# A change to a kernel

A Trainium2 kernel in raw Bass. Each change is traced through the code before it is run; then its result is given, and at the end why.

## The inputs

From the reference program:

~~~python
D_MODEL = 1024
BATCH = 1
SEQ = 512
DEPTH = 2
DEC_BATCH = 8
DEC_SEQ = 1
PAST_LEN = 2048
PAGE_SIZE = 128
N_MIXERS = 2
N_GMLP = (DEPTH + 1) // 2
N_ATT = DEPTH // 2
CHUNK = 128
GMLP_WIDTH = 2 * D_MODEL
GMLP_GROUPS = 8
GMLP_GROUP_DIM = GMLP_WIDTH // GMLP_GROUPS
N_HEADS = 16
HEAD_DIM = D_MODEL // N_HEADS
N_KV_HEADS = 4
GROUP = N_HEADS // N_KV_HEADS
IDX_HEADS = 8
IDX_DIM = 64
TOPK_MAX = 256
Q_BLOCK = 128
ROPE_THETA = 10000.0
IDX_SCALE = (IDX_DIM ** -0.5) * (IDX_HEADS ** -0.5)
ATT_SIZES = (N_HEADS * HEAD_DIM, N_KV_HEADS * HEAD_DIM, N_KV_HEADS * HEAD_DIM,
             IDX_HEADS * IDX_DIM, IDX_DIM, IDX_HEADS)
ATT_PROJ = sum(ATT_SIZES)
PEER_HEADS = 8
N_KEYS = 128
N_EXPERTS = N_KEYS * N_KEYS
PEER_TOPK = 16
PEER_KEY_DIM = 256
PEER_HALF = PEER_KEY_DIM // 2
PEER_BLOCK = 128
EPS = 1e-6
kernel_name = "gmlp_dsa_peer_hybrid_step"
~~~

The reference program's inputs, by name, type and shape:

~~~text
x_prompt: float32 [1, 512, 1024]
x_sample: float32 [8, 1, 1024]
cache_k: float32 [1, 160, 128, 4, 64]
cache_v: float32 [1, 160, 128, 4, 64]
cache_idx_k: float32 [1, 160, 128, 64]
page_table: int32 [8, 16]
norm_mix_g: float32 [2, 1024]
norm_ffn_g: float32 [2, 1024]
gmlp_w_in: float32 [1, 1024, 4096]
gmlp_v_g: float32 [1, 2048]
gmlp_w_s: float32 [1, 8, 128, 128]
gmlp_b_s: float32 [1, 8, 128]
gmlp_w_out: float32 [1, 2048, 1024]
att_w_in: float32 [1, 1024, 2120]
att_q_norm_g: float32 [1, 64]
att_k_norm_g: float32 [1, 64]
att_idx_k_norm_g: float32 [1, 64]
att_w_out: float32 [1, 1024, 1024]
peer_w_q: float32 [2, 1024, 2048]
peer_sub_k1: float32 [2, 128, 128]
peer_sub_k2: float32 [2, 128, 128]
peer_u: float32 [2, 16384, 1024]
peer_v: float32 [2, 16384, 1024]
~~~

## The kernel

This version passes the check below. Parts that the changes do not touch are left out, as marked.

~~~python
import math
from contextlib import ExitStack
import numpy as np
import concourse.bass as bass
from concourse import mybir
F32 = mybir.dt.float32
F32R = mybir.dt.float32r
BF16 = mybir.dt.bfloat16
U32 = mybir.dt.uint32
I32 = mybir.dt.int32
ALU = mybir.AluOpType
ACT = mybir.ActivationFunctionType
AX = mybir.AxisListType.X
P = 128
D = 1024
KC = D // P
TP, TS = 512, 8
T = TP + TS
HT = T // 2
NB = 5
BLOCK = [(b * P, P) for b in range(4)] + [(TP, TS)]
# ... lines 22 to 25 left out
NHEAD, NKV, HD, IH = 16, 4, 64, 8
PH, NK, TOPK = 8, 128, 16
# ... lines 28 to 36 stand in the diff
          ("att", 20), ("ao", 8), ("q1", HTN), ("s1", NK), ("y1", NK)]
BASE = {}
N_SLABS = 0
for _name, _n in PHASES:
    BASE[_name] = N_SLABS
    N_SLABS += _n
LEN = dict(PHASES)
DVE_TILES = {}
_t = 0
for _name, _n in PHASES:
    DVE_TILES[_name] = _t
# ... lines 48 to 52 left out
        self.at = 0
    def up(self, by=1):
        self.at = self.at + by
        return by
# ... lines 57 to 73 left out
def build(nc, a, outs, layers=2):
    LAST_L = layers - 1
    stop_slab = N_SLABS if layers == 2 else BASE["att"]
    es = ExitStack()
    with es:
        def sem(name):
            return es.enter_context(nc.semaphore(name))
        START = 16512
        def at(name, shape, dt, offset):
            assert offset + int(np.prod(shape[1:])) * mybir.dt.size(dt) <= 212800, (name, offset)
            return nc.alloc_sbuf_tensor_at(name, shape, dt, offset=START + offset)
        place = [0]
        def sb(name, shape, dt=F32):
            t = at(name, shape, dt, place[0])
            place[0] += (int(np.prod(shape[1:])) * mybir.dt.size(dt) + 31) // 32 * 32
            return t
        x = sb("x", [P, KC, T])
        h_at = place[0]
        h_hi = sb("h_hi", [P, KC, T], F32R)
        h_lo = sb("h_lo", [P, KC, T], F32R)
# ... lines 94 to 96 left out
        w_lo = [sb(f"w_lo{r}", [P, KC, P], F32R) for r in range(2)]
        ident = sb("ident", [P, P])
        ones = sb("ones", [P, P])
        gains = sb("gains", [P, 4, KC])
# ... lines 101 to 106 stand in the diff
        rms = sb("rms", [P, T])
        rstd = sb("rstd", [P, T])
        top = place[0]
        def region(start=None):
            p = [top if start is None else start]
            def take(name, shape, dt=F32):
                t = at(name, shape, dt, p[0])
                p[0] += (int(np.prod(shape[1:])) * mybir.dt.size(dt) + 31) // 32 * 32
                take.end = p[0]
                return t
            take.end = p[0]
            return take
        take = region()
# ... lines 120 to 138 left out
        take = region()
# ... lines 140 to 150 left out
        topv = take("topv", [P, PH, TOPK])
        topd = take("topd", [P, PH, TOPK])
        topp = take("topp", [P, PH, TOPK], U32)
        row = take("row", [P, 2, PH, TOPK], U32)
# ... lines 155 to 162 stand in the diff
        topvS = take("topvS", [P, 1, TOPK])
        topdS = take("topdS", [P, 1, TOPK])
        toppS = take("toppS", [P, 1, TOPK], U32)
        rowS = take("rowS", [P, 2, 1, TOPK], U32)
# ... lines 167 to 169 left out
        expert = take("expert", [P, TOPK], U32)
# ... lines 171 to 186 stand in the diff
        workS = at("workS", [P, 2, P], F32, rms_at + 1024)
        cworkS = at("cworkS", [P, 1, TOPK * TOPK], F32, rms_at + 1024)
# ... lines 189 to 201 stand in the diff
        qi_at = take.end
# ... lines 203 to 234 left out
        take = region(max(after_tiles, again_take.end))
# ... lines 236 to 269 left out
        tied = at("tied", [P, SK], F32, h_at)
# ... lines 271 to 278 stand in the diff
        loaded, x_loaded = sem("loaded"), sem("x_loaded")
# ... lines 280 to 289 left out
        dve_step, act_step = sem("dve_step"), sem("act_step")
        gate_exp_in, gate_exp_done = sem("gate_exp_in"), sem("gate_exp_done")
        route_done, routeT_done = sem("route_done"), sem("routeT_done")
        slotT_done, hot_done, gate_mm = sem("slotT_done"), sem("hot_done"), sem("gate_mm")
        gate_taken = sem("gate_taken")
        gate_stored = [sem(f"gate_stored{r}") for r in range(2)]
        act_stored = [sem(f"act_stored{r}") for r in range(2)]
        group_loaded = [sem(f"group_loaded{r}") for r in range(2)]
        y_mult, y_hi_done, y_lo_done = sem("y_mult"), sem("y_hi_done"), sem("y_lo_done")
        qS_done, s_sc_done, s_sc_taken = sem("qS_done"), sem("s_sc_done"), sem("s_sc_taken")
        h_rows_done, h_rows_taken = sem("h_rows_done"), sem("h_rows_taken")
        s_gate_in, s_gate_done, expert_done = sem("s_gate_in"), sem("s_gate_done"), sem("expert_done")
# ... lines 302 to 307 stand in the diff
        rms_h_done, rope_done = sem("rms_h_done"), sem("rope_done")
# ... lines 309 to 327 left out
                "k": lambda j: kT2[:, j, :], "v": lambda j: vA[:, j, :], "q": lambda j: qA[:, j, :]}
# ... lines 329 to 335 stand in the diff
            def load(n, r):
                sp.dma_start(raw[r][:], a["slabs"][n].rearrange("p (c m) -> p c m", c=KC)).then_inc(
                    raw_loaded[r], 16)
            sp.dma_start(x[:], a["xT"]).then_inc(x_loaded, 16)
            for r in range(4):
                load(r, r)
            def next_load(q, r):
                sp.wait_ge(hi_done, q * 4 + (r - 3))
                sp.wait_ge(lo_done, q * 4 + (r - 3))
# ... lines 345 to 349 left out
            def peer_loads(l, last):
                q0 = BASE[f"s{l}"] // 4
                H0 = l * 2 * NG
                done = [0]
                def step(q, r):
                    next_load(q + (q0 + 1), r)
                    n = q * 4 + r
                    sp.wait_ge(acc_free_act, n + (l * NK + 3))
                    sp.dma_start(act_d[l][n], gelu[:, r % 2, :]).then_inc(act_stored[r % 2], 16)
                def steps(count):
                    with sp.Fori(done[0] // 4, (done[0] + count) // 4, 1) as q:
                        for r in range(4):
                            step(q, r)
                    done[0] += count
                def store_gates(chunk, cpar, taken):
# ... lines 365 to 379 stand in the diff
                return sp.value_load(table[0:1, bass.ds(b * PAGES + u * UNIT + j, 1)], min_val=0, max_val=NPOOL - 1)
            loads(4, BASE["s0"] + 4)
            peer_loads(0, min(stop_slab, BASE["ao"] + 4))
            if layers == 2:
                sp.wait_ge(att_loaded, 16 * N_ATT)
                with sp.Fori(0, NU, 1) as u:
                    for b in range(0, TS, 2):
                        sp.wait_ge(unit_used, u * TS + (b + 1))
                        for j in range(UNIT):
                            sp.dma_start(unit[b % 4][:, j, :], a["ck"][bass.ds(page(b, u, j), 1)].squeeze(0)).then_inc(
# ... lines 390 to 399 left out
        def _(pe):
            def slab(n, r, par, m_hi, m_lo, start=True, stop=True, free=None, made=None):
# ... lines 402 to 414 left out
                last.then_inc(slab_done, 1)
            def dense(n, r, par, m_hi, m_lo, free, made=None):
                pe.wait_ge(hi_done, n + 1)
                pe.wait_ge(lo_done, n + 1)
# ... lines 419 to 425 stand in the diff
            def norm(k):
# ... lines 427 to 490 left out
            def linear(phase, k=None):
                def steps(i, made=None):
                    for r in range(4):
                        slab(i + (BASE[phase] + r), r % 2, r % 2, hh, hl,
                             free=(acc_free_dve, i + (DVE_TILES[phase] + r + 1)), made=made if r == 0 else None)
# ... lines 496 to 499 left out
            def peer(l):
                base = BASE[f"s{l}"]
                done = [0]
                def s_slab(i, k):
                    dense(i + (base + k), k % 2, k % 2, hh, hl, free=(acc_free_act, i + (ACT_TILES[f"s{l}"] + k + 1)))
                def s_only(count):
                    with pe.Fori(done[0], done[0] + count, 2) as i:
                        s_slab(i, 0)
                        s_slab(i, 1)
                    done[0] += count
                def gates(half, par):
                    pe.wait_ge(hot_done, half + 1)
# ... lines 512 to 518 left out
                H0 = l * 2 * NG
                pe.wait_ge(acc_free_dve, DVE_TILES[f"q{l}"] + HTN + 2)
# ... lines 521 to 531 stand in the diff
                    if b == 3:
# ... lines 533 to 539 stand in the diff
                        pe.wait_ge(gate_taken, 2 * (H0 + b * P // HG) + 2)
                        pe.wait_ge(slotT_done, B)
                    for j in range(4):
                        for k in range(4):
                            ht = 4 * j + k
                            last = pe.matmul(misc[0:w, j, k * P:(k + 1) * P], qT[:, ht, t0:t0 + w],
                                             subk[:, 2 * l + ht % 2, :], start=True, stop=True)
                        last.then_inc(score_done, 1)
                    if b == 0:
                        pe.wait_ge(s_sc_taken, l + 1)
# ... lines 550 to 564 stand in the diff
                def y_group(j, par):
                    for c in range(GRP):
                        m_hi = lambda k: y_hi[par][:, k, :]
                        m_lo = lambda k: y_lo[par][:, k, :]
                        if c == 0:
# ... lines 570 to 578 stand in the diff
                n_rot = [0]
                D0 = DVE_TILES["att"]
# ... lines 581 to 620 left out
                for k in range(STEPS):
# ... lines 622 to 630 left out
                    for half in range(2):
                        rows = slice(half * HD, (half + 1) * HD)
# ... lines 633 to 757 left out
        def _(act):
# ... lines 759 to 767 left out
            def ahead(q, r, last=False):
                if not last:
                    split(q + 1 if r == 3 else q, (r + 1) % 4)
            def norm(k, x_ready):
# ... lines 772 to 777 left out
                for c in range(KC):
                    act.wait_ge(hf_done, k * KC + c + 1)
                    act.activation(h_hi[:, c, :], sq[:, c, :], ACT.Copy).then_inc(h_hi_done, 1)
            act.dma_start(ones[:], a["ones"]).then_inc(x_loaded, 16)
            act.dma_start(gains[:], a["gains"]).then_inc(x_loaded, 16)
            act.dma_start(ident[:], a["ident"]).then_inc(loaded, 16)
            act.dma_start(iota[:], a["iota"]).then_inc(loaded, 16)
            act.dma_start(vgain[:], a["vgain"].partition_broadcast(P)).then_inc(loaded, 16)
            act.dma_start(mbias[:].rearrange("p g t -> p (g t)"), a["mbias"].partition_broadcast(P)).then_inc(loaded, 16)
            act.dma_start(wsT[:], a["wsT"]).then_inc(loaded, 16)
            act.dma_start(wdiag[:], a["wdiag"]).then_inc(loaded, 16)
            act.dma_start(subk[:, 0:2, :], a["subk"][:, 0:2, :]).then_inc(subk_loaded, 16)
            act.dma_start(subk[:, 2:4, :], a["subk"][:, 2:4, :]).then_inc(subk_loaded, 16)
# ... lines 791 to 796 stand in the diff
            def v_steps(q, first):
                for r in range(4):
                    ahead(q, r)
# ... lines 800 to 836 left out
            def plain(phase, last=False):
                q0 = BASE[phase] // 4
                with act.Fori(q0, q0 + LEN[phase] // 4, 1) as q:
                    for r in range(4):
                        ahead(q, r)
# ... lines 842 to 844 left out
            def peer(l):
                q0 = BASE[f"s{l}"] // 4
                B0 = BASE[f"s{l}"]
                done = [0]
                H0 = l * 2 * NG
                def s_step(q, r):
                    ahead(q + q0, r)
                    n = q * 4 + r
# ... lines 853 to 859 stand in the diff
                            s_step(q, r)
                    done[0] += count
                def take_gates(half, cpar, hpar, w=HG):
                    for q in range(2):
                        act.wait_ge(gate_mm, half * 2 + q + 1)
                        t0 = hpar * HG + q * 4
                        act.activation(gout[cpar][:, :, t0:t0 + 4].rearrange("p i t -> p t i"),
                                       misc[:, q, :].rearrange("p (t i) -> p t i", t=4),
                                       ACT.Copy).then_inc(gate_taken, 1)
                J = NK // GRP
                W0 = l * NK
                def load_group(j, par):
                    act.dma_start(abuf[par][:], act_d[l][bass.ds(j * GRP, GRP)].rearrange("i p t -> p i t")).then_inc(
                        group_loaded[par], 16)
                    act.dma_start(gbuf[par][:], gate_d[l][:, :, bass.ds(j * GRP, GRP), :].rearrange(
# ... lines 875 to 888 stand in the diff
                    for j in range(4):
                        act.wait_ge(score_done, 4 * B + j + 1)
                        act.activation(sc[0:w, 4 * j:4 * j + 4, :].rearrange("p k i -> p (k i)"),
# ... lines 892 to 898 stand in the diff
                        act.activation(dot_act[0:SR], dot[0:SR], ACT.Gelu_apprx_tanh).then_inc(dot_act_done, 1)
                    s_only(8)
                    if b == 1:
                        act.wait_ge(s_gate_in, l + 1)
                        act.activation(routeS[0:SR, 2], topdS[0:SR], ACT.Exp).then_inc(s_gate_done, 1)
                    act.wait_ge(gate_exp_in, B + 1)
# ... lines 905 to 917 stand in the diff
                            if r % 2 == 0:
# ... lines 919 to 958 stand in the diff
# ... lines 959 to 1088 left out
        def _(dve):
# ... lines 1090 to 1224 left out
            def routing(l, b):
                t0, w = BLOCK[b]
# ... lines 1227 to 1240 left out
            def sample_dot(l, k):
# ... lines 1242 to 1246 left out
                dve.tensor_tensor_reduce(out=v_sum[0:SR], in0=rows[k % 2][0:SR], in1=h_rows[0:SR], scale=1.0, scalar=0.0,
                                         op0=ALU.mult, op1=ALU.add, accum_out=dot[0:SR, k:k + 1]).then_inc(rows_used, 1)
            def sample_value(l, k):
# ... lines 1250 to 1252 left out
                if k == 0:
                    dve.tensor_scalar(v_sum[0:SR], rows[0][0:SR], weight, None, ALU.mult).then_inc(rows_used, 1)
                else:
# ... lines 1256 to 1261 stand in the diff
                for t in range(HG):
                    dve.tensor_scalar(hot1[par][:, t, :], iota[:], idxT[:, 0, t0 + t:t0 + t + 1], None, ALU.is_equal)
                    last = dve.tensor_scalar(hot_gate[par][:, t, :], iota[:], idxT[:, 1, t0 + t:t0 + t + 1],
                                             gateT[:, t0 + t:t0 + t + 1], ALU.is_equal, ALU.mult)
                last.then_inc(hot_done, 1)
            def peer(l):
# ... lines 1268 to 1272 left out
                H0 = l * 2 * NG
# ... lines 1274 to 1280 left out
                for b, (t0, w) in enumerate(BLOCK[:NDB]):
# ... lines 1282 to 1285 left out
                    if b == 1:
                        dve.wait_ge(s_gate_done, l + 1)
                        shares(SR, 1, routeS, gsumS).then_inc(dve_step, step.up())
                    if b == 2:
                        dve.wait_ge(dot_act_done, l + 1)
                        dve.tensor_tensor(dot_act[0:SR], dot_act[0:SR], routeS[0:SR, 2, 0], ALU.mult).then_inc(
# ... lines 1292 to 1338 stand in the diff
                dve.wait_ge(att_loaded, 16 * N_ATT)
# ... lines 1340 to 1558 left out
        def _(pool):
# ... lines 1560 to 1565 left out
            def ahead(q, r, last=False):
                if not last:
                    split(q + 1 if r == 3 else q, (r + 1) % 4)
            def plain(q0, count):
                with pool.Fori(q0, q0 + count, 1) as q:
                    for r in range(4):
                        ahead(q, r)
# ... lines 1573 to 1584 left out
            def peer(l):
                q0 = BASE[f"s{l}"] // 4
                done = 0
                def fetch(of, l, k, j):
                    if j >= 2:
                        pool.wait_ge(rows_used, j - 1)
                    pool.indirect_dma_start(out=rows[k % 2][0:SR, :], out_offset=None, in_=a[f"{of}{l}"],
                                            in_offset=bass.IndirectOffsetOnAxis(ap=expert[0:SR, k:k + 1], axis=0)).then_inc(
# ... lines 1593 to 1600 stand in the diff
                    plain(q0 + done // 4, 2)
# ... lines 1602 to 1607 left out
                    done += 4
                    for r in range(P // HG):
                        ahead(q0 + (done + r) // 4, r % 4)
# ... lines 1611 to 1640 stand in the diff
                for dst, src in ((cosT, "cos"), (sinT, "sin"), (rot, "rot"), (headones, "headones"), (again, "again"),
# ... lines 1642 to 1648 left out
                def scale(s):
# ... lines 1650 to 1701 left out
def layout(i, layers=2):
# ... lines 1703 to 1718 left out
    arrays = {
# ... lines 1720 to 1729 left out
        "wcaus": (s <= t).astype(f),
# ... lines 1731 to 1736 stand in the diff
        arrays[f"v{l}"] = np.asarray(i["peer_v"])[l]
# ... lines 1738 to 1782 left out
~~~

## The check

Each version is built for the chip and then run in the instruction-level simulator with its race detector on. The run must end, and the outputs must be finite and agree with the reference within bounds. A version can fail by a data race, a semaphore race, a deadlock, NaN or inf, wrong values, a read of memory that it has not written, or a refusal by the build. The simulator fills memory that was never written with NaN and refuses most reads of bytes that still belong to an earlier tile. The race detector takes semaphore waits and drains, with what follows from them, as order. Queue order serves between TensorE's matmuls and transposes, except in the row-tile case below; on another engine it does not order a compute instruction's write after an earlier compute instruction's read, whatever the distance. It also counts as data races, when nothing orders them, two engines on one PSUM bank and 32-partition quadrant, reads included; two matmuls from different row tiles of one tiling mode into one bank and quadrant; and two Pool instructions in which different Q7 cores both read or both write the same 16 partitions, the cores being counted from each operand's start partition. A wait on an engine's compute instruction covers its earlier compute instructions. Most reads of SBUF or PSUM bytes last written under another tensor's name are refused, padding included.

## Change 1, to the kernel above

~~~diff
--- before.py
+++ after.py
@@ -28,9 +28,12 @@
 HTN = 2 * PH
 SLOTS = PH * TOPK
 TG = 16
-NG = TP // TG
+ND = 448
+NSG = (TP - ND) // TG
+NG = ND // TG
 NDB = TP // P
 SR = PH * TS
+RB = 4
 GRP = 8
 LOW = -3.0e38
 PHASES = [("v_in", VT), ("u_in", VT), ("w_out", VT), ("q0", HTN), ("s0", NK), ("y0", NK),
@@ -101,6 +104,7 @@
         iota = sb("iota", [P, P])
         subk = sb("subk", [P, 4, P])
         sel_t = sb("sel_t", [SR, TS])
+        sel_p = sb("sel_p", [P, TG])
         ms_at = place[0]
         ms = sb("ms", [P, T])
         rms_at = place[0]
@@ -155,8 +159,6 @@
         rowf = take("rowf", [P, 2, PH, TOPK])
         route = take("route", [P, 3, PH, TOPK])
         gsum = take("gsum", [P, 2, PH])
-        idxT = take("idxT", [P, 2, TP])
-        gateT = take("gateT", [P, TP])
         keyvS = take("keyvS", [P, 2, TOPK])
         keyiS = take("keyiS", [P, 2, TOPK], U32)
         keyfS = take("keyfS", [P, 2, TOPK])
@@ -171,16 +173,27 @@
         dot = take("dot", [P, TOPK])
         dot_act = take("dot_act", [P, TOPK])
         qS = take("qS", [P, 2, SR])
+        idxT = take("idxT", [P, 2, ND])
+        gateT = take("gateT", [P, ND])
         y_tail = take.end
-        gelu = take("gelu", [P, 2, TP])
+        gelu = take("gelu", [P, 2, ND])
+        gates_at = take.end
         HG = TG // 2
         hot1 = [take(f"hot1_{r}", [P, HG, P]) for r in range(2)]
         hot_gate = [take(f"hot_gate{r}", [P, HG, P]) for r in range(2)]
         gout = [take(f"gout{r}", [P, P, TG]) for r in range(2)]
-        rows_at = take.end
+        gates_end = take.end
         rows = [take(f"rows{r}", [P, D]) for r in range(2)]
         h_rows = take("h_rows", [P, D])
         v_sum = take("v_sum", [P, D])
+        h_sp = at("h_sp", [P, KC, NSG * TG], F32, take.end - 2 * 4 * D)
+        v_out = v_sum
+        routeP = take("routeP", [P, NSG, 3, TOPK])
+        expertP = take("expertP", [P, NSG, TOPK], U32)
+        dotP = take("dotP", [P, TOPK])
+        dot_actP = take("dot_actP", [P, TOPK])
+        weightP = take("weightP", [P, TOPK])
+        hSP = at("hSP", [P, KC, P], F32, ms_at)
         hS = at("hS", [P, KC, SR], F32, ms_at)
         scS = at("scS", [P, 2, P], F32, rms_at)
         candS = at("candS", [P, 1, TOPK, TOPK], F32, rms_at)
@@ -189,13 +202,16 @@
         hotS = at("hotS", [P, 1, TOPK, TOPK], F32, rms_at + 1024)
         take = region()
         abuf, gbuf = [None] * 2, [None] * 2
-        abuf[0], gbuf[0] = take("abuf0", [P, GRP, TP]), take("gbuf0", [P, NG, GRP, TG])
+        abuf[0], gbuf[0] = take("abuf0", [P, GRP, ND]), take("gbuf0", [P, NG, GRP, TG])
         assert take.end <= sc_at
-        y_hi = [take("y_hi0", [P, GRP, TP], F32R), h_hi]
-        y_lo = [take("y_lo0", [P, GRP, TP], F32R), h_lo]
+        y_hi = [take("y_hi0", [P, GRP, ND], F32R), h_hi]
+        y_lo = [take("y_lo0", [P, GRP, ND], F32R), h_lo]
+        rows_p = rows + [take("rows_p2", [P, D])]
         assert take.end <= y_tail
-        abuf[1], gbuf[1] = take("abuf1", [P, GRP, TP]), take("gbuf1", [P, NG, GRP, TG])
-        assert take.end <= rows_at
+        take = region(gates_at)
+        abuf[1], gbuf[1] = take("abuf1", [P, GRP, ND]), take("gbuf1", [P, NG, GRP, TG])
+        rows_p.append(take("rows_p3", [P, D]))
+        assert take.end <= gates_end
         take = region()
         kiT = take("kiT", [P, T])
         wiT = take("wiT", [P, T])
@@ -271,8 +287,9 @@
         assert h_take.end <= h_at + 2 * 4 * KC * T
         acc = es.enter_context(nc.psum_tensor("acc", [P, 2, 2, 512], F32))
         misc = es.enter_context(nc.psum_tensor("misc", [P, 4, 512], F32))
-        act_d = [nc.dram_tensor(f"act_d{l}", [NK, P, TP], F32).ap() for l in range(2)]
+        act_d = [nc.dram_tensor(f"act_d{l}", [NK, P, ND], F32).ap() for l in range(2)]
         gate_d = [nc.dram_tensor(f"gate_d{l}", [NG, P, NK, TG], F32).ap() for l in range(2)]
+        route_d = [nc.dram_tensor(f"route_d{l}", [NSG, TG, 3, PH, TOPK], F32).ap() for l in range(2)]
         raw_loaded = [sem(f"raw_loaded{r}") for r in range(4)]
         hi_done, lo_done, slab_done = sem("hi_done"), sem("lo_done"), sem("slab_done")
         acc_free_dve, acc_free_act = sem("acc_free_dve"), sem("acc_free_act")
@@ -302,6 +319,11 @@
         rows_loaded = [sem(f"rows_loaded{r}") for r in range(2)]
         rows_used, dots_done, dot_act_done = sem("rows_used"), sem("dots_done"), sem("dot_act_done")
         v_sum_done, s_y_done, s_y_added = sem("v_sum_done"), sem("s_y_done"), sem("s_y_added")
+        p_route_stored, p_route_loaded, p_expert_done = sem("p_route_stored"), sem("p_route_loaded"), sem("p_expert_done")
+        p_hS_done, p_h_rows_done = sem("p_hS_done"), sem("p_h_rows_done")
+        p_rows_loaded = [sem(f"p_rows_loaded{r}") for r in range(RB)]
+        p_rows_used, p_act_done = sem("p_rows_used"), sem("p_act_done")
+        p_v_out_done, p_y_done, p_y_added = sem("p_v_out_done"), sem("p_y_done"), sem("p_y_added")
         stored = sem("stored")
         att_loaded, sqh_done, traw_done = sem("att_loaded"), sem("sqh_done"), sem("traw_done")
         hs_done, hs_taken, rot_done = sem("hs_done"), sem("hs_taken"), sem("rot_done")
@@ -329,7 +351,10 @@
         oS_tok_done, oS_turned = sem("oS_tok_done"), sem("oS_turned")
         ra_done, ra_used, rrms_done, rrms_used = sem("ra_done"), sem("ra_used"), sem("rrms_done"), sem("rrms_used")
         block = es.enter_context(nc.Block())
-        N_CONST = 9
+        TAIL = 2 * TOPK - 8
+        Y_FIRST = 2 * TOPK - TAIL
+        STEPS_OF = [min(P, ND - b * P) // HG for b in range(NDB)]
+        N_CONST = 10
         N_ATT = 13
         @block.sync
         def _(sp):
@@ -365,15 +390,27 @@
                     sp.wait_ge(gate_taken, taken)
                     sp.dma_start(gate_d[l][chunk], gout[cpar][:]).then_inc(gate_stored[cpar], 16)
                 for b in range(4):
-                    steps(12)
+                    if b < 3:
+                        steps(12)
+                    else:
+                        steps(8)
+                        sp.wait_ge(route_done, l * NDB + 4)
+                        sp.dma_start(route_d[l].rearrange("g t k h s -> (g t) k h s"),
+                                     route[P - NSG * TG:P]).then_inc(p_route_stored, 16)
+                        steps(4)
+                        sp.wait_ge(p_route_stored, 16 * (l + 1))
+                        for g in range(NSG):
+                            for h in range(PH):
+                                sp.dma_start(routeP[h * TG:(h + 1) * TG, g], route_d[l][g, :, :, h]).then_inc(
+                                    p_route_loaded, 16)
                     q1 = done[0] // 4
-                    with sp.Fori(q1, q1 + P // HG // 4, 1) as q:
+                    with sp.Fori(q1, q1 + STEPS_OF[b] // 4, 1) as q:
                         for r in range(4):
                             step(q, r)
                             if r % 2:
                                 half = q * 4 + (b * P // HG - 4 * q1 + r + H0)
                                 store_gates(q * 2 + (b * P // TG - 2 * q1 + r // 2), r // 2, half * 2 + 4)
-                    done[0] += P // HG
+                    done[0] += STEPS_OF[b]
                 steps(NK - done[0])
                 loads(BASE[f"s{l}"] + NK + 4, last)
             def page(b, u, j):
@@ -419,7 +456,7 @@
                 pe.wait_ge(*free)
                 for c in range(KC):
                     for w, m in ((w_hi[r], m_hi), (w_hi[r], m_lo), (w_lo[r], m_hi)):
-                        last = pe.matmul(acc[:, par, 0, :], w[:, c, :], m(c)[:, 0:TP],
+                        last = pe.matmul(acc[:, 0, par, 0:ND], w[:, c, :], m(c)[:, 0:ND],
                                          start=c == 0 and w is w_hi[r] and m is m_hi,
                                          stop=c == KC - 1 and w is w_lo[r])
                 last.then_inc(slab_done, 1)
@@ -521,11 +558,11 @@
                 pe.wait_ge(subk_loaded, 16 * (l + 1))
                 pe.wait_ge(qS_done, l + 1)
                 for j in range(2):
-                    last = pe.matmul(acc[0:SR, 1, 0, j * P:(j + 1) * P], qS[:, j, :], subk[:, 2 * l + j, :],
+                    last = pe.matmul(acc[0:SR, 0, 1, j * P:(j + 1) * P], qS[:, j, :], subk[:, 2 * l + j, :],
                                      start=True, stop=True)
                 last.then_inc(s_sc_done, 1)
                 for c in range(KC):
-                    last = pe.transpose(acc[0:SR, c // 4, 1, (c % 4) * P:(c % 4 + 1) * P], hS[:, c, :], ident[:])
+                    last = pe.transpose(acc[0:SR, 1, c // 4, (c % 4) * P:(c % 4 + 1) * P], hS[:, c, :], ident[:])
                 last.then_inc(h_rows_done, 1)
                 for b, (t0, w) in enumerate(BLOCK[:NDB]):
                     B = l * NDB + b
@@ -533,7 +570,7 @@
                         pe.wait_ge(v_sum_done, l + 1)
                         pe.wait_ge(h_rows_taken, l + 1)
                         for c in range(KC):
-                            last = pe.matmul(acc[:, 0, 1, c * TS:(c + 1) * TS], v_sum[0:SR, c * P:(c + 1) * P],
+                            last = pe.matmul(acc[:, 1, 0, c * TS:(c + 1) * TS], v_sum[0:SR, c * P:(c + 1) * P],
                                              sel_t[:], start=True, stop=True)
                         last.then_inc(s_y_done, 1)
                     if b:
@@ -550,15 +587,33 @@
                     s_only(12)
                     pe.wait_ge(route_done, B + 1)
                     pe.wait_ge(score_taken, 4 * (B + 1))
+                    wd = min(w, ND - t0)
                     for k in range(3):
-                        last = pe.transpose(misc[:, 2, k * P:k * P + w],
-                                            route[0:w, k].rearrange("p h k -> p (h k)"), ident[0:w, 0:w])
+                        last = pe.transpose(misc[:, 2, k * P:k * P + wd],
+                                            route[0:wd, k].rearrange("p h k -> p (h k)"), ident[0:wd, 0:wd])
                     last.then_inc(routeT_done, 1)
-                    with pe.Fori(0, P // HG, 4) as i:
+                    with pe.Fori(0, STEPS_OF[b], 4) as i:
                         for r in range(4):
                             s_slab(i, done[0] + r)
                             gates(i + (H0 + b * P // HG + r), r % 2)
-                    done[0] += P // HG
+                    done[0] += STEPS_OF[b]
+                def group_h(g):
+                    pe.wait_ge(p_hS_done, l * NSG + g + 1)
+                    if g == 0:
+                        pe.wait_ge(s_y_added, l + 1)
+                    else:
+                        pe.wait_ge(p_rows_used, (l * NSG + g - 1) * 2 * TOPK + TOPK)
+                    for c in range(KC):
+                        last = pe.transpose(acc[:, 1, c // 4, (c % 4) * P:(c % 4 + 1) * P], hSP[:, c, :], ident[:])
+                    last.then_inc(p_h_rows_done, 1)
+                def group_y(g):
+                    pe.wait_ge(p_v_out_done, l * NSG + g + 1)
+                    for c in range(KC):
+                        last = pe.matmul(misc[:, 2, c * TG:(c + 1) * TG], v_out[:, c * P:(c + 1) * P], sel_p[:],
+                                         start=True, stop=True)
+                    last.then_inc(p_y_done, 1)
+                s_only(2)
+                group_h(0)
                 s_only(NK - done[0])
                 base = BASE[f"y{l}"]
                 W0 = l * NK
@@ -570,9 +625,14 @@
                             pe.wait_ge(y_lo_done, j * GRP + (W0 + GRP))
                         dense(j * GRP + (base + c), c % 2, c % 2, m_hi, m_lo,
                               free=(acc_free_dve, j * GRP + (DVE_TILES[f"y{l}"] + c + 1)))
-                with pe.Fori(0, NK // GRP, 2) as j:
-                    y_group(j, 0)
-                    y_group(j + 1, 1)
+                for g in range(NSG):
+                    if g + 1 < NSG:
+                        group_h(g + 1)
+                    y_group(4 * g, 0)
+                    y_group(4 * g + 1, 1)
+                    group_y(g)
+                    y_group(4 * g + 2, 0)
+                    y_group(4 * g + 3, 1)
             def attention():
                 base = BASE["att"]
                 norm_at = [0]
@@ -791,6 +851,7 @@
             act.dma_start(wcaus[:], a["wcaus"]).then_inc(loaded, 16)
             act.dma_start(weye[:], a["weye"]).then_inc(loaded, 16)
             act.dma_start(sel_t[:], a["sel_t"]).then_inc(loaded, 16)
+            act.dma_start(sel_p[:], a["sel_p"]).then_inc(loaded, 16)
             split(0, 0, first=True)
             act.wait_ge(x_loaded, 48)
             norm(0, None)
@@ -853,7 +914,7 @@
                     par = r % 2
                     act.wait_ge(slab_done, n + (B0 + 1))
                     act.wait_ge(act_stored[par], (q * 2 + (l * NK // 2 + r // 2 + 1)) * 16)
-                    act.activation(gelu[:, par, :], acc[:, par, 0, :], ACT.Gelu_apprx_tanh).then_inc(acc_free_act, 1)
+                    act.activation(gelu[:, par, :], acc[:, 0, par, 0:ND], ACT.Gelu_apprx_tanh).then_inc(acc_free_act, 1)
                 def s_only(count):
                     with act.Fori(done[0] // 4, (done[0] + count) // 4, 1) as q:
                         for r in range(4):
@@ -875,14 +936,15 @@
                         "n p i t -> p n i t")).then_inc(group_loaded[par], 16)
                 def load_first():
                     for par in range(2):
-                        act.wait_ge(act_stored[par], (l * NK // 2 + GRP // 2 + 1) * 16)
+                        act.wait_ge(act_stored[par], (l * NK // 2 + 2 * GRP // 2 + 1) * 16)
                         act.wait_ge(gate_stored[par], ((l + 1) * NG // 2 + 1) * 16)
                     load_group(0, 0)
+                    load_group(1, 1)
                 def hi_part(j, c, par):
                     act.wait_ge(y_mult, j * GRP + (W0 + c + 1))
-                    act.activation(y_hi[par][:, c, 0:TP], abuf[par][:, c, :], ACT.Copy).then_inc(y_hi_done, 1)
+                    act.activation(y_hi[par][:, c, 0:ND], abuf[par][:, c, :], ACT.Copy).then_inc(y_hi_done, 1)
                 act.wait_ge(s_sc_done, l + 1)
-                act.activation(scS[0:SR], acc[0:SR, 1, 0, 0:2 * P].rearrange("p (s i) -> p s i", s=2),
+                act.activation(scS[0:SR], acc[0:SR, 0, 1, 0:2 * P].rearrange("p (s i) -> p s i", s=2),
                                ACT.Copy).then_inc(s_sc_taken, 1)
                 for b, (t0, w) in enumerate(BLOCK[:NDB]):
                     B = l * NDB + b
@@ -892,7 +954,7 @@
                                        misc[0:w, j, :], ACT.Copy).then_inc(score_taken, 1)
                     if b == 0:
                         act.wait_ge(h_rows_done, l + 1)
-                        act.activation(h_rows[0:SR].rearrange("p (k d) -> p k d", k=2), acc[0:SR, :, 1, :],
+                        act.activation(h_rows[0:SR].rearrange("p (k d) -> p k d", k=2), acc[0:SR, 1],
                                        ACT.Copy).then_inc(h_rows_taken, 1)
                     if b == 2:
                         act.wait_ge(dots_done, l + 1)
@@ -905,13 +967,15 @@
                     act.activation(route[0:w, 2], topd[0:w], ACT.Exp).then_inc(gate_exp_done, 1)
                     s_only(4)
                     act.wait_ge(routeT_done, B + 1)
-                    act.activation(idxT[:, :, t0:t0 + w], misc[:, 2, 0:2 * P].rearrange("p (k t) -> p k t", k=2)[:, :, 0:w],
+                    wd = min(w, ND - t0)
+                    act.activation(idxT[:, :, t0:t0 + wd],
+                                   misc[:, 2, 0:2 * P].rearrange("p (k t) -> p k t", k=2)[:, :, 0:wd],
                                    ACT.Copy).then_inc(act_step, step.up())
                     act.wait_ge(act_step, step.at)
-                    act.activation(gateT[:, t0:t0 + w], misc[:, 2, 2 * P:2 * P + w], ACT.Copy).then_inc(slotT_done, 1)
+                    act.activation(gateT[:, t0:t0 + wd], misc[:, 2, 2 * P:2 * P + wd], ACT.Copy).then_inc(slotT_done, 1)
                     C0 = b * P // TG
                     q1 = done[0] // 4
-                    with act.Fori(q1, q1 + P // HG // 4, 1) as q:
+                    with act.Fori(q1, q1 + STEPS_OF[b] // 4, 1) as q:
                         for r in range(4):
                             s_step(q, r)
                             cpar = r // 2
@@ -919,40 +983,43 @@
                                 act.wait_ge(gate_stored[cpar], (q + (C0 // 2 - q1 + 1 + l * NG // 2)) * 16)
                             half = q * 4 + (C0 * 2 - 4 * q1 + r + H0)
                             take_gates(half, cpar, r % 2)
-                    done[0] += P // HG
+                    done[0] += STEPS_OF[b]
+                def group_act(g):
+                    act.wait_ge(p_rows_used, (l * NSG + g) * 2 * TOPK + TOPK)
+                    act.activation(dot_actP[:], dotP[:], ACT.Gelu_apprx_tanh).then_inc(p_act_done, 1)
+                def group_out(g):
+                    act.wait_ge(p_rows_used, (l * NSG + g + 1) * 2 * TOPK)
+                    if g:
+                        act.wait_ge(p_y_done, l * NSG + g)
+                    act.activation(v_out[:].rearrange("p (k d) -> p k d", k=2), misc[:, 0:2, :], ACT.Copy).then_inc(
+                        p_v_out_done, 1)
                 s_only(8)
                 load_first()
-                s_only(4)
-                assert NK - done[0] == 4
+                s_only(NK - 4 - done[0])
                 q = done[0] // 4
                 for r in range(4):
                     s_step(q, r)
-                    if r >= 2:
-                        for c in range(GRP // 2):
-                            hi_part(0, (r - 2) * GRP // 2 + c, 0)
-                for par in range(2):
-                    act.wait_ge(act_stored[par], ((l + 1) * (NK // 2) + 1) * 16)
-                for par in range(2):
-                    act.wait_ge(gate_stored[par], ((l + 1) * NG // 2 + 1) * 16)
-                act.wait_ge(hot_done, H0 + 2 * NG)
-                load_group(1, 1)
+                    if r == 0:
+                        group_act(0)
+                    for c in range(2 * r, 2 * r + 2):
+                        hi_part(0, c, 0)
                 yq0 = BASE[f"y{l}"] // 4
-                def y_group(jh, par, last):
-                    j = jh * 2 + par
-                    if last < 2:
-                        act.wait_ge(y_lo_done, j * GRP + (W0 + GRP))
-                        load_group(j + 2, par)
+                for j in range(J):
+                    par = j % 2
+                    if 0 < j < J - 1:
+                        act.wait_ge(y_lo_done, W0 + j * GRP)
+                        load_group(j + 1, 1 - par)
                     for c in range(GRP):
-                        ahead(j * 2 + (yq0 + c // 4), c % 4, last=(l == LAST_L and last == 3 and c == GRP - 1))
-                        if last < 3:
+                        n = j * GRP + c
+                        ahead(yq0 + n // 4, n % 4, last=l == LAST_L and n == NK - 1)
+                        if j + 1 < J:
                             if c == 0:
                                 act.wait_ge(slab_done, j * GRP + BASE[f"y{l}"])
                             hi_part(j + 1, c, 1 - par)
-                with act.Fori(0, J // 2 - 1, 1) as jh:
-                    y_group(jh, 0, 0)
-                    y_group(jh, 1, 0)
-                y_group(J // 2 - 1, 0, 2)
-                y_group(J // 2 - 1, 1, 3)
+                        if n % 32 == Y_FIRST % 32 + TOPK and n // 32 < NSG - 1:
+                            group_act(n // 32 + 1)
+                        if n % 32 == Y_FIRST % 32 + 1 and n // 32 < NSG:
+                            group_out(n // 32)
             def attention():
                 base = BASE["att"]
                 q0 = base // 4
@@ -1256,6 +1323,44 @@
                     dve.wait_ge(rows_used, j)
                     dve.scalar_tensor_tensor(v_sum[0:SR], rows[k % 2][0:SR], weight, v_sum[0:SR], ALU.mult,
                                              ALU.add).then_inc(rows_used, 1)
+            def group_rows(l, g):
+                if g:
+                    dve.wait_ge(p_h_rows_done, l * NSG + g)
+                dve.tensor_copy(hSP[:].rearrange("p c (h t) -> p c h t", h=PH),
+                                h_sp[:, :, g * TG:(g + 1) * TG].unsqueeze(2).to_broadcast([P, KC, PH, TG])).then_inc(
+                    p_hS_done, 1)
+            def group_dot(l, g, k):
+                i = l * NSG * 2 * TOPK + g * 2 * TOPK + k
+                if k == 0:
+                    dve.wait_ge(p_h_rows_done, l * NSG + g + 1)
+                dve.wait_ge(p_rows_loaded[i % RB], 16 * (i // RB + 1))
+                row = rows_p[i % RB]
+                dve.tensor_tensor_reduce(out=row[:].rearrange("p (k d) -> p k d", k=2), in0=acc[:, 1],
+                                         in1=row[:].rearrange("p (k d) -> p k d", k=2), scale=1.0, scalar=0.0,
+                                         op0=ALU.mult, op1=ALU.add, accum_out=dotP[:, k:k + 1]).then_inc(p_rows_used, 1)
+            def group_value(l, g, k):
+                i = l * NSG * 2 * TOPK + g * 2 * TOPK + TOPK + k
+                total = misc[:, 0:2, :]
+                if k == 0:
+                    dve.wait_ge(p_act_done, l * NSG + g + 1)
+                    dve.tensor_tensor(weightP[:], dot_actP[:], routeP[:, g, 2], ALU.mult).then_inc(dve_step, step.up())
+                    dve.wait_ge(dve_step, step.at)
+                    if g:
+                        dve.wait_ge(p_v_out_done, l * NSG + g)
+                dve.wait_ge(p_rows_loaded[i % RB], 16 * (i // RB + 1))
+                row = rows_p[i % RB][:].rearrange("p (k d) -> p k d", k=2)
+                if k == 0:
+                    dve.tensor_scalar(total, row, weightP[:, 0:1], None, ALU.mult).then_inc(p_rows_used, 1)
+                else:
+                    dve.wait_ge(p_rows_used, i)
+                    dve.scalar_tensor_tensor(total, row, weightP[:, k:k + 1], total, ALU.mult, ALU.add).then_inc(
+                        p_rows_used, 1)
+            def group_add(l, g):
+                dve.wait_ge(p_y_done, l * NSG + g + 1)
+                t0 = ND + g * TG
+                dve.tensor_tensor(x[:, :, t0:t0 + TG], x[:, :, t0:t0 + TG],
+                                  misc[:, 2, 0:KC * TG].rearrange("p (c t) -> p c t", c=KC), ALU.add).then_inc(
+                    p_y_added, 1)
             def one_hots(half, t0, par, first):
                 if not first:
                     dve.wait_ge(gate_mm, half * 2 - 2)
@@ -1292,47 +1397,79 @@
                             dve_step, step.up())
                         dve.wait_ge(dve_step, step.at)
                     dve.wait_ge(slotT_done, B + 1)
-                    for r in range(w // HG):
+                    if b == 3:
+                        dve.wait_ge(s_y_done, l + 1)
+                        dve.tensor_tensor(x[:, :, TP:T], x[:, :, TP:T],
+                                          acc[:, 1, 0, 0:KC * TS].rearrange("p (c t) -> p c t", c=KC),
+                                          ALU.add).then_inc(s_y_added, 1)
+                        dve.tensor_tensor(h_sp[:], h_hi[:, :, ND:TP].bitcast(F32), h_lo[:, :, ND:TP].bitcast(F32),
+                                          ALU.add).then_inc(dve_step, step.up())
+                        dve.wait_ge(dve_step, step.at)
+                        group_rows(l, 0)
+                    for r in range(STEPS_OF[b]):
                         half = H0 + t0 // HG + r
                         one_hots(half, t0 + r * HG, r % 2, half < 2)
                         if b == 1:
                             sample_dot(l, r)
                         if b == 2:
                             sample_value(l, r)
+                        if b == 3 and r == 3:
+                            dve.wait_ge(p_route_loaded, 16 * NSG * PH * (l + 1))
+                            dve.scalar_tensor_tensor(expertP[:], routeP[:, :, 0], float(NK), routeP[:, :, 1], ALU.mult,
+                                                     ALU.add).then_inc(p_expert_done, 1)
                     if b == 1:
                         dve.wait_ge(rows_used, l * 2 * TOPK + TOPK)
                         dve.sem_inc(dots_done, 1)
                     if b == 2:
                         dve.wait_ge(rows_used, (l + 1) * 2 * TOPK)
                         dve.sem_inc(v_sum_done, 1)
-                dve.wait_ge(s_y_done, l + 1)
-                dve.tensor_tensor(x[:, :, TP:T], x[:, :, TP:T],
-                                  acc[:, 0, 1, 0:KC * TS].rearrange("p (c t) -> p c t", c=KC), ALU.add).then_inc(s_y_added, 1)
                 W0 = l * NK
                 J = NK // GRP
                 GL0 = l * (J // 2)
-                def weigh(j, jh, c, par):
+                def weigh(j, c):
+                    par = j % 2
                     if c == 0:
-                        dve.wait_ge(group_loaded[par], jh * 32 + 32 * (GL0 + 1))
+                        dve.wait_ge(group_loaded[par], 32 * (GL0 + j // 2 + 1))
                     dve.tensor_tensor(abuf[par][:, c, :].rearrange("p (n t) -> p n t", t=TG),
                                       abuf[par][:, c, :].rearrange("p (n t) -> p n t", t=TG),
                                       gbuf[par][:, :, c, :], ALU.mult).then_inc(y_mult, 1)
+                def low_part(j, c):
+                    par = j % 2
+                    dve.wait_ge(y_hi_done, W0 + j * GRP + c + 1)
+                    dve.tensor_tensor(y_lo[par][:, c, 0:ND], abuf[par][:, c, :], y_hi[par][:, c, 0:ND].bitcast(F32),
+                                      ALU.subtract).then_inc(y_lo_done, 1)
+                def sparse(i):
+                    g, k = divmod(i, 2 * TOPK)
+                    if k < TOPK:
+                        group_dot(l, g, k)
+                    else:
+                        group_value(l, g, k - TOPK)
+                    if k == TOPK and g + 1 < NSG:
+                        group_rows(l, g + 1)
+                for i in range(TOPK):
+                    sparse(i)
                 for c in range(GRP):
-                    weigh(0, 0, c, 0)
-                def y_group(jh, par, last):
-                    for c in range(GRP):
-                        j = jh * 2 + par
-                        if not last:
-                            weigh(j + 1, jh + par, c, 1 - par)
-                        dve.wait_ge(slab_done, j * GRP + (BASE[f"y{l}"] + c + 1))
-                        dve.wait_ge(acc_free_dve, j * GRP + (DVE_TILES[f"y{l}"] + c + 2 - GRP + 1))
-                        dve.tensor_tensor(x[:, c, 0:TP], x[:, c, 0:TP], acc[:, c % 2, 0, :],
-                                          ALU.add).then_inc(acc_free_dve, 1)
-                with dve.Fori(0, J // 2 - 1, 1) as jh:
-                    y_group(jh, 0, False)
-                    y_group(jh, 1, False)
-                y_group(J // 2 - 1, 0, False)
-                y_group(J // 2 - 1, 1, True)
+                    weigh(0, c)
+                for c in range(GRP):
+                    sparse(TOPK + c)
+                    low_part(0, c)
+                for n in range(NK):
+                    j, c = divmod(n, GRP)
+                    if j + 1 < J:
+                        if c == 0:
+                            weigh(j + 1, 0)
+                        if c + 1 < GRP:
+                            weigh(j + 1, c + 1)
+                    if TAIL + n < NSG * 2 * TOPK:
+                        sparse(TAIL + n)
+                    if j + 1 < J:
+                        low_part(j + 1, c)
+                    if n % 32 == 18 and n // 32 < NSG:
+                        group_add(l, n // 32)
+                    dve.wait_ge(slab_done, BASE[f"y{l}"] + n + 1)
+                    dve.wait_ge(acc_free_dve, DVE_TILES[f"y{l}"] + n + 2 - GRP + 1)
+                    dve.tensor_tensor(x[:, c, 0:ND], x[:, c, 0:ND], acc[:, 0, c % 2, 0:ND],
+                                      ALU.add).then_inc(acc_free_dve, 1)
             def attention():
                 base = BASE["att"]
                 n_norm, n_rot = [0], [0]
@@ -1593,8 +1730,8 @@
                         rows_loaded[k % 2], 16)
                 for b in range(NDB):
                     if b not in (1, 2):
-                        plain(q0 + done // 4, 3 + P // HG // 4)
-                        done += 12 + P // HG
+                        plain(q0 + done // 4, 3 + STEPS_OF[b] // 4)
+                        done += 12 + STEPS_OF[b]
                         continue
                     j0 = l * 2 * TOPK + (TOPK if b == 2 else 0)
                     of = "u" if b == 1 else "v"
@@ -1611,30 +1748,26 @@
                         if r < TOPK - 2:
                             fetch(of, l, r + 2, j0 + r + 2)
                     done += P // HG
-                plain(q0 + done // 4, (NK - 4 - done) // 4)
-                done = NK - 4
-                W0 = l * NK
-                J = NK // GRP
-                def low_part(j, c, par):
-                    pool.wait_ge(y_hi_done, j * GRP + (W0 + c + 1))
-                    pool.tensor_tensor(y_lo[par][:, c, 0:TP], abuf[par][:, c, :], y_hi[par][:, c, 0:TP].bitcast(F32),
-                                       ALU.subtract).then_inc(y_lo_done, 1)
-                for r in range(4):
-                    ahead(q0 + done // 4, r)
-                    if r >= 2:
-                        for c in range(GRP // 2):
-                            low_part(0, (r - 2) * GRP // 2 + c, 0)
-                yq0 = BASE[f"y{l}"] // 4
-                def y_group(j, par, last):
-                    for c in range(GRP):
-                        ahead(j * 2 + (yq0 + c // 4), c % 4, last=l == LAST_L and last and c == GRP - 1)
-                        if not last:
-                            low_part(j + 1, c, 1 - par)
-                with pool.Fori(0, J - 2, 2) as j:
-                    y_group(j, 0, False)
-                    y_group(j + 1, 1, False)
-                y_group(J - 2, 0, False)
-                y_group(J - 1, 1, True)
+                def group_fetch(i):
+                    g, k = divmod(i, 2 * TOPK)
+                    n = l * NSG * 2 * TOPK + i
+                    if n >= RB:
+                        pool.wait_ge(p_rows_used, n - RB + 1)
+                    of = "u" if k < TOPK else "v"
+                    pool.indirect_dma_start(out=rows_p[n % RB][:], out_offset=None, in_=a[f"{of}{l}"],
+                                            in_offset=bass.IndirectOffsetOnAxis(
+                                                ap=expertP[:, g, k % TOPK:k % TOPK + 1], axis=0)).then_inc(
+                        p_rows_loaded[n % RB], 16)
+                fetched = 0
+                for n in range(done, 2 * NK):
+                    ahead(q0 + n // 4, n % 4, last=l == LAST_L and n == 2 * NK - 1)
+                    if n == done:
+                        pool.wait_ge(p_expert_done, l + 1)
+                        for par in range(2):
+                            pool.wait_ge(gate_stored[par], ((l + 1) * NG // 2 + 1) * 16)
+                    while fetched < min(n - done + 3, NSG * 2 * TOPK):
+                        group_fetch(fetched)
+                        fetched += 1
             peer(0)
             if layers == 2:
                 pool.wait_ge(acc_free_dve, DVE_TILES["att"] + 2)
@@ -1731,6 +1864,7 @@
         "weye": np.eye(TS, dtype=f),
         "subk": keys,
         "sel_t": np.tile(np.eye(TS, dtype=f), (PH, 1)),
+        "sel_p": np.tile(np.eye(TG, dtype=f), (PH, 1)),
     }
     for l in range(layers):
         arrays[f"u{l}"] = np.asarray(i["peer_u"])[l]
~~~

### Trace

1. Hunks, in order.
 - Constants: ND=448, NSG=4, NG=28, RB=4.
 - `sel_p` is added. `idxT`, `gateT` and `gelu` shrink to ND. `h_sp`, `v_out`, `routeP`, `expertP`, `dotP`, `dot_actP`, `weightP` and `hSP` are added.
 - `abuf`, `gbuf`, `y_hi` and `y_lo` shrink; pair 1 moves to `gates_at`; `rows_p2` and `rows_p3` are added.
 - `act_d` shrinks, `route_d` is added, and a set of p_ semaphores appears.
 - SP: route store and 32 loads in b=3; `STEPS_OF` = 16, 16, 16, 8.
 - PE: dense slabs use `acc[:, 0, par]`; the sample score matmuls use `acc[0:SR, 0, 1]`, the other sample work and `group_h` use `acc[:, 1]`; `group_y` uses misc bank 2.
 - ACT: gelu from the new banks, two groups loaded early, the late `act_stored` and `hot_done` waits removed, the y loop unrolled, `group_act` and `group_out` added.
 - DVE: group work, and `low_part` moved here from Pool. Pool: `group_fetch`.

2. Space. Main region: `sel_p` +64, `idxT`/`gateT` -768, `gelu` -512, `routeP` +768, `expertP` +256, three [P,16] tiles +192. The sum is 0. `abuf` and `gbuf` take 14336 bytes each. Pair 1 plus `rows_p3` is 28672+4096=32768, and hot1+hot_gate+gout is 8192+8192+16384=32768, so `assert take.end <= gates_end` holds exactly. The y assert: the old total of 65536 fitted, the new total is 61440, and `y_tail` fell by 768. `hSP` needs 4096 bytes over `ms`+`rms`, which hold 4160. Closed.

3. Does `h_sp` damage live data? It takes 2048 bytes at the start of `h_rows`; `v_out` is the separate `v_sum`. The last `h_rows` reader is `sample_dot`, closed by `dve.wait_ge(rows_used, l * 2 * TOPK + TOPK)`. `hSP` lies over `hS` and the sample routing tiles: PE finished `hS` before `s_y_done`, and DVE's own earlier reads are covered by `dve.wait_ge(dve_step, step.at)` before `group_rows(l, 0)`.

4. Route path. Token 448 is partition 64 of block 3, and `route[P - NSG * TG:P]` starts at 64. Stored waits are 16(l+1). Loads are 4*8=32 DMAs, 512 per layer, matching `16 * NSG * PH * (l + 1)`. Could SP deadlock on `route_done` after `steps(8)`? ACT reaches the gate exponential after its own `s_only(8)`, so it needs no SP step beyond 8. Closed.

5. Banks. Dense uses banks 0 and 1; `group_h` uses 2 and 3, guarded by `s_y_added` for g=0 and by `p_rows_used` = 16, 48, 80 for g=1, 2, 3 (layer 0), each after the previous group's last dot. Running sums sit in misc 0:2. DVE's first write there waits for `p_act_done`, issued after ACT's last gate read; each later group waits for `p_v_out_done`. `group_y(g)` writes misc 2 after `p_v_out_done`, which follows `p_rows_used` 32(g+1) and so the previous `group_add`. Each new DVE instruction has only one PSUM tensor input. Closed.

6. Gate counts. 28 chunks give 14 per parity. The last wait is (14+1)*16 in layer 0 and (28+1)*16 in layer 1, with one initial credit. Removed `hot_done` wait: the hot tiles are released through `gate_mm`, `gate_taken` and `gate_stored`, which `load_first` awaits before `load_group(1, 1)`. Closed.

7. DVE, ACT and Pool progress. TAIL=24, Y_FIRST=8. DVE at n=0 runs `sparse(24)`, at n=7 `sparse(31)`. ACT `group_out(0)` at n=9 needs 32 uses: met. PE `group_y(0)` follows slab 15; `group_add` comes at n=18. `group_act(1)` at n=24 needs 48, reached by `sparse(47)` at n=23; DVE's `sparse(48)` at n=24 then waits for it, after both weighs ACT needs. A middle trip, g=2: `group_out` at n=73 needs 96, reached at n=71. Last: `sparse(127)` at n=103, `group_out(3)` at 105, `group_add(3)` at 114.

8. Pool at y slab m fetches index 26+m and waits for 23+m uses, which is DVE slab m-2. DVE at slab n needs index 24+n, fetched at m=n-2. No cycle. Rotation: index i reuses slot i%4 after i-3 uses. `weightP` rewritten at index 48: `p_act_done` follows 48 uses, so the old reads are covered.

9. Group loads. `abuf[1-par]` is reused after `act.wait_ge(y_lo_done, W0 + j * GRP)`: group j-1 has been subtracted, and its hi parts precede that. `group_loaded` expects 32*(j//2+1): 8 loads per parity, correct. That is the SBUF side only.

10. DRAM side: which wait orders the read of `act_d[l]` after SP's store? The stores are `sp.dma_start(act_d[l][n], gelu[:, r % 2, :]).then_inc(act_stored[r % 2], 16)`. `load_first` waits for (l*64+8+1)*16, that is with one initial credit 8 stores per parity: slabs 0 to 15, groups 0 and 1. Later groups depend on the waits inside `s_step`: `act_stored[par], (q * 2 + (l * NK // 2 + r // 2 + 1)) * 16`. At q=31, r=2, l=0 this is 64*16, the credit plus 63 stores of parity 0, through slab 124. At r=3 it is 64*16 on parity 1, through slab 125. Groups 2 to 14 are thereby covered, ending at slab 119.

11. Group 15 is loaded at j=14 and reads `act_d` 120 to 127. Slabs 126 and 127 need count 65*16 on each parity. The removed lines waited for exactly that, `((l + 1) * (NK // 2) + 1) * 16`, and directly before the load the new y loop waits only for `y_lo_done`. DVE's `weigh` waits for the load, not the stores; Pool waits for `gate_stored`, whose last store was issued before slabs 126 and 127; no printed SP line waits for `act_stored`.

12. Could a later SP load, awaited through `raw_loaded`, stand in? The Trainium skill's page "DMA: Bandwidth & Descriptors" says that completion is not FIFO per issuing engine and that only a DMA's own full semaphore count shows its data landed. So a later transfer proves nothing about stores 126 and 127. The distance of some 110 slabs makes stale values unlikely, but supplies no order.

13. Other transitions: the y tail now leaves bank 1 in use by slab 127, where the first attention slab may write. That slab needs the norm of finished x; the norm's own bank lines are left out and are not judged.

14. Weighing: numbers, space, banks and progress close. The one open access is the `act_d` read for group 15 against the stores of slabs 126 and 127, in layer 0 on every schedule, since no semaphore wait joins them. The forecast is a DRAM data race; a pass remains possible if the detector takes the SP DMA stream as ordered.

Verdict before the run: it fails with a data race (chance of passing: 27 in 100).

### Result

The version deadlocked.

~~~text
DeadlockException: Deadlock detected!
simulate(): machine quiescent with 6 timeline(s) still parked — deadlock:
  Core 0: PL waits for DVE, DVE waits for ACT, ACT waits for PE, PE waits for PL.
  The program has branches, so an instruction said to be still to come may never run.
  Core 0: PL is stuck at I-32273 (RegisterMove, just before kernel.py:1757): p_rows_used (Sem179) is 16 and must be >= 17. DVE I-26263 (TensorScalarPtr, kernel.py:1353) would add 1, but comes 2 instructions after I-26260, where DVE is stuck; 239 more instructions would add to it.
  Core 0: DVE is stuck at I-26260 (TensorTensor, kernel.py:1346): p_act_done (Sem180) is 0 and must be >= 1. ACT I-19863 (Activation, kernel.py:989) would add 1, but comes 2 instructions after I-19860, where ACT is stuck; 7 more instructions would add to it.
  Core 0: ACT is stuck at I-19860 (EventSemaphore, just before kernel.py:917): slab_done (Sem106) is 188 and must be >= 189. PE I-6765 (Matmult, kernel.py:459) adds 1 on each pass of its loop, and PE is stuck in that loop at I-6740; 317 more instructions would add to it.
  Core 0: PE is stuck at I-6740 (RegisterAlu, just before kernel.py:459): lo_done (Sem105) is 188 and must be >= 189. PL I-32277 (TensorTensor, kernel.py:1701) would add 1, but comes 3 instructions after I-32273, where PL is stuck; 367 more instructions would add to it.
  ... the rest is left out
~~~

## Trying a fix

The message shows four engines in a ring in layer 0. Pool issues index i at local slab `104 + i - 2`. Index 20 falls at slab 122 and needs `20 - RB + 1` = 17 uses of `p_rows_used`. The 17th is DVE's first `group_value`, which needs `p_act_done`. ACT issues it only after `s_step` of local slab 124, hence `slab_done` 189. PE lacks that slab's low part, `lo_done` 189, which Pool makes at slab 123. The change put `group_act(0)` after that step; trace step 8 counted only the y slabs. With the fetch lead and the ring of `RB` slots kept, a repair must free the activation by slab 123. Its 16 dots are already there, so moving it keeps the fetch lead; delaying fetches would alter more. Groups 1 to 3 have slack. Apart from this ring, step 11's missing `act_stored` wait for group 15 is restored too.

~~~diff
--- before.py
+++ after.py
@@ -999,7 +999,7 @@
                 q = done[0] // 4
                 for r in range(4):
-                    s_step(q, r)
                     if r == 0:
                         group_act(0)
+                    s_step(q, r)
                     for c in range(2 * r, 2 * r + 2):
                         hi_part(0, c, 0)
@@ -1009,4 +1009,7 @@
                     if 0 < j < J - 1:
                         act.wait_ge(y_lo_done, W0 + j * GRP)
+                        if j == J - 2:
+                            for s in act_stored:
+                                act.wait_ge(s, ((l + 1) * (NK // 2) + 1) * 16)
                         load_group(j + 1, 1 - par)
                     for c in range(GRP):
~~~

Before slab 124 ACT needs 16 uses, whose last fetch belongs to slab 117, so the ring opens. Later fetches 21 to 23 need 18 to 20 uses, each made before the `low_part` that needs the next slab. The activation still follows the last gate read. The restored waits ask for 65 and 129 increments of 16 per parity, all supplied. The risk is an access in the y phase or attention that the deadlock kept from running. Chance of passing: 66 in 100.

The patched version passed the check.

The pass confirms that calling `group_act(0)` before `s_step` opens the ring; the patched version was not run on a chip. This cures the deadlock. It gives up running the activation behind slab 124's gelu. A shorter lead in `min(n - done + 3, ...)` is another place, untested. "Pool issues index i at local slab `104 + i - 2`" is false for 0 and 1: both go out at 104. The `act_stored` waits play no part in the ring and were not tested alone, so the pass does not show that they were needed.

## Why change 1 failed

The deciding rule comes from the code and the message: an engine parked on a wait issues nothing later in its program. The waits are real semaphores that no increment can satisfy, so a chip would hang too.

Before the change Pool's last s slabs held no gather. The sample gathers of blocks 1 and 2 were fetched in separate blocks, with `dot_act_done` produced between them, so no fetch there needed a use that waited for a slab prepared after it.

The trace in hindsight. Step 7 went wrong. It covers "DVE, ACT and Pool progress" but starts at y slab 0 and first checks `group_act(1)`; `group_act(0)`, placed among the last four s slabs, was never run. Step 8's "No cycle" holds only for the y slabs it counted; its own rule, index i after i-3 uses, was not applied at n=122. Step 14's statement that progress closes is false for the same reason.

Step 12 overstated the page "DMA: Bandwidth & Descriptors". Full completion of a later SP DMA using all 16 engines does cover SP's earlier writes on them, because each increment is strongly ordered after that engine's earlier writes; the page's counterexample is a later k = 1 DMA. The 128-partition slab loads that SP issues after slab 127's store likely use 16 engines, and ACT likely needs them before j=14. The patched version adds `act_stored` waits there, so its pass neither shows nor refutes the race claimed in steps 11 and 14; it was not established. Step 14's "no semaphore wait joins them" therefore claims more than the printed lines support.

To carry over. When gathers with a few-slot ring are placed in the engine stream that also prepares matmul operands, compute the loop trip of the first fetch needing a later-stage use. Then check that nothing on which that use depends, on any engine, waits for a slab prepared after that fetch, including in the transition before the steady loop.
